# A change to a kernel

A Trainium2 kernel in raw Bass. Each change is traced through the code before it is run; then its result is given, and at the end why.

## The inputs

From the reference program:

~~~python
D_MODEL = 1024
BATCH = 1
SEQ = 512
DEPTH = 1
DEC_BATCH = 8
DEC_SEQ = 8
PAST_LEN = 1024
PAGE_SIZE = 128
GLA_HEADS = 4
GLA_DK = 64
GLA_DV = 128
GLA_GATE_RANK = 16
GLA_TAU = 16.0
GLA_CHUNK = 64
NSA_HEADS = 8
NSA_KV_HEADS = 2
NSA_GROUP = NSA_HEADS // NSA_KV_HEADS
NSA_HD = 64
CMP_LEN = 32
CMP_STRIDE = 16
SEL_BLOCK = 64
N_SEL = 8
WINDOW = 512
NSA_QBLOCK = 128
N_EXPERTS = 32
TOP_K = 4
D_EXPERT = 1024
SWIGLU_LIMIT = 7.0
SWIGLU_ALPHA = 1.702
MOE_BLOCK = 128
RMS_EPS = 1e-6
NEG_INF = -1e30
FORCE_SCORE = 1e4
GLA_QK_WIDTH = GLA_HEADS * GLA_DK
GLA_WIDTH = GLA_HEADS * GLA_DV
NSA_WIDTH = NSA_HEADS * NSA_HD
NSA_KV_WIDTH = 2 * NSA_KV_HEADS * NSA_HD
IN_SPLITS = (GLA_QK_WIDTH, GLA_QK_WIDTH, GLA_WIDTH, GLA_WIDTH, GLA_GATE_RANK,
             NSA_WIDTH, NSA_KV_WIDTH, NSA_KV_WIDTH, NSA_KV_WIDTH, 3 * NSA_HEADS)
D_IN = sum(IN_SPLITS)
MIX_WIDTH = GLA_WIDTH + NSA_WIDTH
kernel_name = "hymba_gla_nsa_moe_adaln_step"
~~~

The reference program's inputs, by name, type and shape:

~~~text
x_prompt: float32 [1, 512, 1024]
x_sample: float32 [8, 8, 1024]
c_prompt: float32 [1, 1024]
c_sample: float32 [8, 1024]
cache_cmp: float32 [1, 80, 128, 2, 2, 64]
cache_sel: float32 [1, 80, 128, 2, 2, 64]
state_win: float32 [1, 8, 512, 2, 2, 64]
state_gla: float32 [1, 8, 4, 64, 128]
page_table: int32 [8, 8]
w_ada: float32 [1, 1024, 6144]
b_ada: float32 [1, 6144]
g_mix: float32 [1, 1024]
g_ffn: float32 [1, 1024]
w_in: float32 [1, 1024, 2856]
w_a2: float32 [1, 16, 256]
b_a: float32 [1, 256]
g_gla: float32 [1, 128]
phi_pe: float32 [1, 2, 32, 64]
phi_w: float32 [1, 2, 2048, 64]
w_out: float32 [1, 1024, 1024]
w_router: float32 [1, 1024, 32]
b_router: float32 [1, 32]
w_gate: float32 [1, 32, 1024, 1024]
b_gate: float32 [1, 32, 1024]
w_up: float32 [1, 32, 1024, 1024]
b_up: float32 [1, 32, 1024]
w_down: float32 [1, 32, 1024, 1024]
b_down: float32 [1, 32, 1024]
g_final: float32 [1024]
~~~

## The kernel

This version passes the check below. Parts that the changes do not touch are left out, as marked.

~~~python
from contextlib import ExitStack
import numpy as np
import concourse.bass as bass
from concourse import mybir
F32 = mybir.dt.float32
F32R = mybir.dt.float32r
BF16 = mybir.dt.bfloat16
I32 = mybir.dt.int32
U32 = mybir.dt.uint32
ALU = mybir.AluOpType
ACT = mybir.ActivationFunctionType
AX = mybir.AxisListType
P = 128
D = 1024
KT = D // P
SEQ = 512
NSEQ, TS = 8, 8
NTOK = SEQ + NSEQ * TS
TILES = [(t * P, P) for t in range(SEQ // P)] + [(SEQ, NSEQ * TS)]
NT = len(TILES)
ST = NT - 1
PAST, PAGE = 1024, 128
GH, DK, DV, GRANK, CHUNK = 4, 64, 128, 16, 64
KVH, GRP, HD = 2, 4, 64
NE, TOPK, DE = 32, 4, 1024
# ... lines 26 to 31 stand in the diff
NEG = -1e30
C_GQ, C_GK, C_GV, C_GR = 0, 256, 512, 1024
C_GA = 1536
# ... lines 35 to 44 left out
def constants():
    p = np.arange(P)[:, None]
    cols, parts, at = {}, [], 0
# ... lines 48 to 82 left out
class Core:
    def __init__(self, nc, ctx, io):
        self.nc, self.ctx, self.io = nc, ctx, io
        self.arena_at = (nc.sbuf_base + 31) // 32 * 32
        self.arena = ctx.enter_context(nc.sbuf_tensor("arena", [P, ARENA], F32))
        self.psum = ctx.enter_context(nc.psum_tensor("banks", [P, 8, 512], F32))
        self.top = 0
        self.sems, self.carried = [], []
    def sem(self, name, carry=False):
# ... lines 92 to 101 left out
    def named(self, name, at, words):
        return self.nc.alloc_sbuf_tensor_at(name, [P, words], F32, offset=self.arena_at + 4 * at)
    def take(self, words):
        at = self.top
        self.top += (words + 7) // 8 * 8
        return self.arena[:, at:at + words]
    def const(self, name):
        at, n = CONST_COLS[name]
        return self.consts[:, at:at + n]
class Programs:
    pass
class Stack:
    def __init__(self, core, at, end, tensor=None):
        self.tensor, self.at, self.end = core.arena if tensor is None else tensor, at, end
    def take(self, words):
        at = self.at
        self.at += (words + 7) // 8 * 8
        assert self.at <= self.end, (self.at, self.end)
        return self.tensor[:, at:at + words]
def linker(engine, sem, count=None):
    count = [0] if count is None else count
    def link(ins):
        count[0] += 1
        ins.then_inc(sem, 1)
        engine.wait_ge(sem, count[0])
    return link
def bcast(ap, dim, n):
    shape = list(ap.shape)
    return ap.unsqueeze(dim).to_broadcast(shape[:dim] + [n] + shape[dim:])
# ... lines 131 to 139 left out
    own = Stack(core, core.z0, core.z0 + 2 * KT * CW)
    core.e1, core.e2, core.cum, core.kend = (own.take(2 * NTOK).rearrange("p (j n) -> p j n", j=2) for _ in range(4))
    core.dec = own.take(32).rearrange("p (j c) -> p j c", j=2)
    core.z_gla = own.at
def project(core):
    nc, io, ps = core.nc, core.io, core.psum
# ... lines 146 to 149 left out
    own = Stack(core, core.z0, ARENA)
    CH = KT * CW
    landing, low, high = (core.named(name, own.at + at * CH, n * CH)
                          for name, at, n in (("w_in_landing", 0, 3), ("w_in_low", 0, 3), ("w_in_high", 3, 2)))
    own.take(3 * CH)
    early = [core.arena[:, own.at + i * 4 * D:own.at + (i + 1) * 4 * D].rearrange("p (k n) -> p k n", k=2) for i in range(4)]
# ... lines 156 to 173 left out
    late = [core.arena[:, i * 2 * D:(i + 1) * 2 * D] for i in range(2)]
# ... lines 175 to 211 left out
    s_dve, s_act = core.sem("dve_p1"), core.sem("act_p1")
    core.s_const = s_const
    core.mod_d = nc.dram_tensor("modulation", [9, 6 * D], F32).ap()
    core.s_modout = core.sem("mod_out", carry=True)
    core.phi = core.arena[:, 0:2 * GAPS * P].rearrange("p (c l n) -> p c l n", c=2, l=GAPS)
    core.s_phi = core.sem("phi_in", carry=True)
# ... lines 218 to 562 left out
            def product(c, t, kt):
                t0, n = TILES[t]
                for j, (h, w) in enumerate(terms(c, kt)):
                    last = pe.matmul(ps[0:n, 4 + t, 0:CW], h[:, kt, t0:t0 + n].bitcast(F32R),
                                     w.bitcast(F32R), start=(kt == 0 and j == 0),
                                     stop=(kt == KT - 1 and j == 2))
                return last
# ... lines 570 to 620 left out
def gla(core):
    nc, io, ps = core.nc, core.io, core.psum
    proj, feat, mix = core.proj, core.feat, core.mix
    ident = core.const("ident")
    own = Stack(core, core.z_gla, core.z1 - 2 * DV - NSEQ * 2 * DV)
    CH = SEQ // CHUNK
# ... lines 627 to 650 left out
    s_dve, s_act = core.sem("dve_p2"), core.sem("act_p2")
    core.s_kvout = core.sem("kv_stored", carry=True)
    core.n_kvout = 0
# ... lines 654 to 656 left out
    PAIRS = [(0, 2 * P), (2 * P, 2 * P), (SEQ, NTOK - SEQ)]
    def qk_ps(p, k):
        bank, at, n = (2 * p + k, 0, PAIRS[p][1]) if p < 2 else (7, 128 * k, PAIRS[p][1])
# ... lines 660 to 665 left out
        bank, i = (e + 2 * (t // 2), t % 2) if t < ST else (4 + e, 0)
# ... lines 667 to 669 left out
        bank, i = (6 + t // 2, t % 2) if t < ST else (4, 0)
        return ps[0:TILES[t][1], bank, 256 * i:256 * i + 256]
    def update_at(c):
        bank = (6 if c < CH // 2 else 0) + c % 2
# ... lines 674 to 676 left out
        bank = (6 if b < NSEQ // 2 else 0) + b % (NSEQ // 2) // 2
        return ps[:, bank, 256 * (b % 2):256 * (b % 2) + 256].rearrange("p (j v) -> p j v", j=2)
    def out_at(t, e):
        bank, i = (2 + 2 * (t // 2) + e, t % 2) if t < ST else (4 + e, 0)
# ... lines 681 to 959 left out
SLOTS = 8
# ... lines 961 to 963 left out
    own = Stack(core, 0, core.z_consts)
    own.take(2 * GAPS * P)
    early = own.take(SLOTS // 2 * 512).rearrange("p (u n) -> p u n", u=SLOTS // 2)
    core.pages = [early[:, i, :] for i in range(SLOTS // 2)]
    core.pe_in = own.take(P)
    core.page_no = own.take(64).bitcast(I32)
    core.r4 = own.take(2 * GH * NT).rearrange("p (a t h) -> p a t h", a=2, t=NT)
    core.keep(core.s_phi)
    core.s_pageno = core.sem("page_numbers_in", carry=True)
    core.s_page = [[core.sem(f"page_in{i}_{u}", carry=True) for u in range(2)] for i in range(SLOTS)]
# ... lines 974 to 982 left out
    own = Stack(core, GQF * NTOK + 2 * SEQ // P * 256, GAF * NTOK, flat)
    core.identb, core.identx, core.causalx = (own.take(P // 2).bitcast(BF16) for _ in range(3))
    core.kzc = own.take(KVH * NCMP_P)
    own = Stack(core, GAF * NTOK + 2 * P, NF * NTOK, flat)
    core.maskb = own.take((P + 256 + 8 + 8 * NCMP_P) // 2).bitcast(BF16)
    core.qs = core.mix[:, ST, 512:1024].rearrange("p (b n) -> p b n", b=NSEQ)
def compress(core):
    nc, io, ps = core.nc, core.io, core.psum
    proj, ident = core.proj, core.const("ident")
    own = Stack(core, core.z0, core.z1)
    NB = NCMP_S
    core.kc = own.take((NSEQ + 1) * NB).rearrange("p (s n) -> p s n", n=NB)
    core.vc = own.take((NSEQ + 1) * P).rearrange("p (s n) -> p s n", n=P)
    kc, vc = core.kc, core.vc
    core.z_att = own.at
    phi, pe_in = core.phi, core.pe_in
    late = own.take(SLOTS // 2 * 512).rearrange("p (u n) -> p u n", u=SLOTS // 2)
    core.pages = pages = core.pages + [late[:, i, :] for i in range(SLOTS // 2)]
# ... lines 1001 to 1004 left out
    part = own.take(2 * 296).rearrange("p (c n) -> p c n", c=2)
# ... lines 1006 to 1019 left out
        src = ps[:, n % 4, :]
# ... lines 1021 to 1212 left out
    core.z_past = core.z1 - 4 * PAST // PAGE * 256 - 64
    top = Stack(core, core.z_past, core.z1)
    core.table = top.take(64).bitcast(I32)
    core.sel = top.take(4 * PAST // PAGE * 256).rearrange("p (u k n) -> p u k n", u=4, k=PAST // PAGE)
    core.win = core.proj[:, 0:ST, 0:SEQ // P * 256].rearrange("p u (k n) -> p u k n", k=SEQ // P)
    core.s_table = core.sem("table2_in", carry=True)
    more = core.feat.rearrange("p i n -> p (i n)")[:, GQF * NTOK:GQF * NTOK + 2 * SEQ // P * 256]
    core.more_win = more.rearrange("p (u k n) -> p u k n", u=2, k=SEQ // P)
    core.s_sel = [core.sem(f"sel_in{i}", carry=True) for i in range(HELD)]
    core.s_win = [core.sem(f"old_win_in{i}", carry=True) for i in range(HELD)]
# ... lines 1223 to 1241 left out
    nc, io, ps = core.nc, core.io, core.psum
    proj, feat, mix, ident, kc, vc = core.proj, core.feat, core.mix, core.const("ident"), core.kc, core.vc
    past_buffers(core)
    own = Stack(core, core.z_att, core.z_past)
    core.gates = own.take(NT * 24).rearrange("p (t n) -> p t n", t=NT)
    core.z_samp = own.at
# ... lines 1248 to 1269 left out
    s_dve = core.sem("dve_p4")
# ... lines 1271 to 1486 left out
    at = core.z1 - 2 * PAST // PAGE * 256
    wout1 = core.arena[:, at:core.z1].rearrange("p (k n) -> p k n", k=KT)
    return wout0, wout1, y0
def sample_attention(core):
    nc, io, ps = core.nc, core.io, core.psum
    proj, feat, mix, ident, kc, vc = core.proj, core.feat, core.mix, core.const("ident"), core.kc, core.vc
    gates, identb, maskb = core.gates, core.identb, core.maskb
    own = Stack(core, core.z_samp, core.z1 - 4 * PAST // PAGE * 256 - 64)
    low = Stack(core, 0, core.z_consts)
# ... lines 1496 to 1514 left out
    core.nsa_d = nsa_d = nc.dram_tensor("nsa_rows", [KVH, GRP, NSEQ, TS, HD], F32).ap()
# ... lines 1516 to 1518 left out
    core.wout0, core.wout1, core.y0 = output_buffers(core)
    wout0, wout1, y0 = core.wout0, core.wout1, core.y0
    core.s_right = [core.sem(f"w_out_right_in{a}", carry=True) for a in range(2)]
# ... lines 1522 to 1536 left out
    core.s_rout = s_rout = [core.sem(f"res_out{u}", carry=True) for u in range(2)]
    s_wo, s_turned, s_kept, s_yp, s_y = (core.sem(n) for n in (
        "w_out_left_in", "mix_turned_ps", "mix_turned", "y_left_ps", "y_left"))
    s_dve = core.sem("dve_p5")
    def evacuate(eng, n, copy):
        kind, i, r = rounds[n]
        src = ps[:, T0 + n % 3, :]
# ... lines 1544 to 1554 left out
    with nc.Block() as block:
# ... lines 1556 to 1728 left out
        def _(pe):
# ... lines 1730 to 1738 left out
            def keys(i):
                for r in range(6):
# ... lines 1741 to 1748 left out
                    for k in range(4):
                        src = past_page(core, b, 4 * q + k)[:, 0:P] if q < 2 else past_window(core, b)[:, k, 0:P]
# ... lines 1751 to 1864 left out
def routing_tables(core):
    words = 3 * 512
    own = Stack(core, 0, words, core.named("routing", core.z_consts - words, words))
    core.xg = own.take(D)
    core.row_of, core.weight_of = own.take(NSLOT).bitcast(I32), own.take(NSLOT)
    core.tokens, core.none = own.take(1).bitcast(I32), own.take(1).bitcast(I32)
    core.blocks = own.take(NSLOT + 5).bitcast(I32)
# ... lines 1872 to 1886 stand in the diff
    cmpk, ek = core.cmpk, core.ek
    dve.memset(ones, 1.0)
    dve.tensor_copy(ek[:, 0:NE], core.const("iota_e"))
# ... lines 1890 to 1895 left out
    link(dve.tensor_tensor(cmpk[one], bcast(oend[one, :], 1, OVER), bcast(core.const("iota_k")[one, 0:OVER], 2, NE),
                           ALU.is_le))
    link(dve.tensor_reduce(ek[one, NE:NSLOT], cmpk[one], AX.X, ALU.add))
    link(dve.tensor_scalar(ek[one, NE:NSLOT], ek[one, NE:NSLOT], float(NE - 1), None, ALU.min))
    for i in range(5):
        link(dve.tensor_scalar(ek[one, NSLOT + i:NSLOT + i + 1], oend[one, NE - 1:NE], float(NE - i), None, ALU.add))
    return dve.tensor_copy(core.blocks[one, :], ek[one, :])
def place_overflow(core, dve, link):
    over, one4, first, oidx, at_over = core.over, core.one4, core.first, core.oidx, core.at_over
    dve.tensor_tensor(core.starts, core.oh, bcast(bcast(core.ostart, 1, TOPK), 1, NT), ALU.mult)
    link(dve.tensor_scalar(one4, over, 1.0, None, ALU.max))
# ... lines 1907 to 1917 stand in the diff
def router_programs(core):
    nc, io, ps = core.nc, core.io, core.psum
    x, mix, ident = core.x, core.mix, core.const("ident")
    routing_tables(core)
    own = Stack(core, core.pf, core.z1)
    core.gate2 = own.take(2 * D).rearrange("p (w n) -> p w n", w=2)
    core.z_moe = own.at
# ... lines 1925 to 1929 left out
    core.w, core.mats, core.s_w = expert_weights(core)
    late = Stack(core, core.z_late, ARENA - N_SPLIT)
# ... lines 1932 to 1951 stand in the diff
    gffn, br, junk = own.take(D), own.take(NE), own.take(D)
    h2 = [own.take(D) for _ in range(2)] + [gffn]
    z_turned = own.at - 416
    small = Stack(core, core.z_moe + LANDING * QK * D + 368, core.z_moe + LANDING * QK * D + 512)
    low4, wt4 = (small.take(2 * TOPK).rearrange("p (t j) -> p t j", j=TOPK) for _ in range(2))
    vals = small.take(2 * TOPK * 3).rearrange("p (m w) -> p m w", w=3)
    wsum, first1 = small.take(NT), small.take(NT)
    own = Stack(core, ARENA - N_SPLIT, ARENA - N_SPLIT + 2 * QK * D)
# ... lines 1960 to 1978 left out
    upper.at = ARENA - 2 * KT * P
# ... lines 1980 to 1984 left out
    THREE = 3 * NE
    y_at = core.z_moe + LANDING * QK * D + 368 + 3 * D
    begin = [core.arena[:, at:at + D] for at in (ARENA - 2 * KT * P, ARENA - KT * P, y_at)]
    core.cmpk = core.arena[:, z_turned:z_turned + OVER * NE].rearrange("p (k e) -> p k e", e=NE)
    core.ek = core.arena[:, z_turned + OVER * NE:z_turned + OVER * NE + NSLOT + 5]
    at_junk = mix[:, 0, :]
    core.h2_d = nc.dram_tensor("h2_rows", [NTOK, D], F32).ap()
    core.ffn_d = nc.dram_tensor("ffn_rows", [NTOK, D], F32).ap()
    core.bias_d = nc.dram_tensor("bias_parts", [NE, D // BQ, 3, 2, BQ], BF16).ap()
    (s_w, s_b, s_rt, s_exps, s_exd, s_mt, s_mta, s_mtd, s_yp, s_res, s_rs, s_h, s_h2o, s_htp, s_ht, s_lp,
     s_lg, s_nv, s_ew, s_ohr, s_rk, s_place, s_tb, s_tab, s_bp, s_bo, s_wb, s_bd) = (core.sem(n) for n in (
# ... lines 1996 to 1999 left out
    s_dve, s_act, s_pool = core.sem("dve_p6"), core.sem("act_p6"), core.sem("pool_p6")
# ... lines 2001 to 2004 left out
    s_expw, s_expwT, s_expwa, s_expwd = (core.sem(n) for n in (
        "expert_weights", "expert_weights_turned", "expert_weights_rounded", "expert_weights_split"))
    s_bs = core.sem("down_bias_split")
    s_in_first, s_half, s_xtp = (core.sem(n) for n in ("first_block_marked", "first_half_ps", "xT_ps"))
    s_bg, s_bga = core.sem("begin_ps"), core.sem("begin_read")
    s_begun = [core.sem(f"begin_out{i}") for i in range(3)]
    part = Programs()
# ... lines 2012 to 2014 left out
    def sync(sp):
# ... lines 2016 to 2021 left out
        def load_x(t):
            t0, n = TILES[t]
            src = io["x_prompt"][0, t0:t0 + n, :] if t < ST else io["x_sample"].rearrange("b t d -> (b t) d")
# ... lines 2025 to 2075 left out
    def tensor(pe):
# ... lines 2077 to 2134 left out
        def first_rows(t):
# ... lines 2136 to 2138 left out
            for kt in range(KT):
                last = pe.matmul(ps[:, 6 + kt // 4, (kt % 4) * P:(kt % 4 + 1) * P], v[0:n, kt, :], in_first[t][0:n, :],
                                 start=(t == 0 and kt % 4 == 0), stop=(t == ST and kt % 4 == 3))
                if t == ST and kt == KT // 2 - 1:
                    last.then_inc(s_half, 1)
            if t == ST:
                last.then_inc(s_xtp, 1)
        def turn_shares(tiles):
            pe.wait_ge(s_expw, tiles[-1] + 1)
            if tiles[0] == 0:
                pe.wait_ge(s_res, NT)
            for t in tiles:
                n = TILES[t][1]
                at = ps[0:THREE, 4, t * P:t * P + n] if t < ST else ps[0:THREE, 5, 128:128 + n]
                last = pe.transpose(at, expw[0:n, t].rearrange("p a e -> p (a e)"), ident[0:n, 0:n])
            last.then_inc(s_expwT, 1)
# ... lines 2155 to 2161 stand in the diff
            for c in range(2):
                last = pe.matmul(ps[0:n, 4 + c, :], expwT[0:THREE, t0:t0 + n].bitcast(F32R),
# ... lines 2164 to 2174 stand in the diff
        for t in range(NT):
            project_out(t, range(KT // 2))
# ... lines 2177 to 2197 left out
    def scalar(act):
# ... lines 2199 to 2204 left out
        def rows_T(t):
            n = TILES[t][1]
            act.wait_ge(s_htp, t + 1)
            act.activation(h2T[:, :, 0:n].rearrange("p (a k) n -> p a k n", a=2),
                           ps[:, 0:2, 0:4 * n].rearrange("p a (k n) -> p a k n", k=4), ACT.Copy).then_inc(s_ht, 1)
        def weights(t):
# ... lines 2211 to 2215 left out
        for t, (t0, n) in enumerate(TILES):
# ... lines 2217 to 2224 left out
            act.activation(stat[0:n, NT + t:NT + t + 1], stat[0:n, t:t + 1], ACT.Sqrt,
                           scale=1.0 / D, bias=core.const("eps")[0:n, :]).then_inc(s_rs, 1)
# ... lines 2227 to 2233 left out
        def copy_shares(t0, n, src, count):
            act.wait_ge(s_expwT, count)
            act.wait_ge(s_h2o, 16 * NT)
# ... lines 2237 to 2247 stand in the diff
            act.dma_start(core.ffn_d[t0:t0 + n, :], begin[b][0:n, :]).then_inc(s_begun[b], 16)
        def shares_T():
            copy_shares(0, SEQ, ps[0:THREE, 4, :], 1)
            copy_shares(SEQ, NTOK - SEQ, ps[0:THREE, 5, 128:128 + NTOK - SEQ], 2)
        return rows_T, weights, shares_T, begin_read
    def vector(dve):
        link = linker(dve, s_dve)
        dve.tensor_copy(beforeb, core.const("before"))
        dve.tensor_copy(onesb, bcast(core.const("one")[:, 0], 1, P)).then_inc(s_wb, 1)
# ... lines 2257 to 2263 stand in the diff
            dve.wait_ge(s_exps if who else s_exp[1], 32 * NSEQ if who else 16)
            if not who:
# ... lines 2266 to 2284 left out
        def shares(t):
# ... lines 2286 to 2291 left out
            dve.tensor_copy(expw[0:n, t, 1:3, :], bcast(expw[0:n, t, 0, :], 1, 2)).then_inc(s_expw, 1)
# ... lines 2293 to 2304 left out
        def place(a, b):
            m = (b - a) * TOPK
            tiles = slice(a * TOPK, b * TOPK)
            r, o, low, w4, v = rank[:, a:b, :], over[:, a:b, :], low4[:, 0:b - a, :], wt4[:, 0:b - a, :], vals[:, 0:m, :]
# ... lines 2309 to 2323 left out
        def split_shares(t0, n, src, count):
            low = slice(NE, 2 * NE)
            dve.wait_ge(s_expwa, count)
            dve.tensor_tensor(expwT[low, t0:t0 + n].bitcast(F32R), src, expwT[low, t0:t0 + n], ALU.subtract).then_inc(s_expwd, 1)
        for t, (t0, n) in enumerate(TILES):
# ... lines 2329 to 2361 left out
            if t == 2:
                dve.wait_ge(s_bs, 1)
                low = slice(2 * NE, THREE)
                dve.tensor_tensor(bsplit[low, :].bitcast(F32R), bdown[low, :], bsplit[low, :], ALU.subtract).then_inc(s_bs, 1)
# ... lines 2366 to 2376 left out
        def shares_low():
            split_shares(0, SEQ, ps[NE:2 * NE, 4, :], 1)
# ... lines 2379 to 2385 stand in the diff
LIMIT, ALPHA = 7.0, 1.702
def is_zero(n):
    return isinstance(n, int) and n == 0
QK = KT // 4
N_SPLIT = 2 * 4 * QK * D + 4 * KT * P
# ... lines 2391 to 2403 left out
RING_Q = 4
COUNT_AT = 16
def output_and_experts(core):
    router = router_programs(core)
# ... lines 2408 to 2410 left out
    split = core.named("split", ARENA - N_SPLIT, N_SPLIT)
    high, rest = [split[:, i * RING_Q * QK * D:(i + 1) * RING_Q * QK * D].rearrange("p (s k n) -> p s k n", s=RING_Q, k=QK)
                  for i in range(2)]
    xh, xl, ah, al = (split[:, n_split - (4 - i) * KT * P:n_split - (3 - i) * KT * P] for i in range(4))
# ... lines 2415 to 2429 left out
    GB, UB, DB, TB = 0, 2, 4, 6
    s_bias = [core.sem(f"bias_in{i}") for i in range(2)]
    s_high, s_rest, s_used = (core.sem(n) for n in ("quarters_rounded", "quarters_split", "quarters_used"))
    s_xg = core.s_xg
    s_xtp, s_begun, s_counted = router.s_xtp, router.s_begun, core.sem("blocks_counted")
    s_ones, s_rowo, s_xh, s_xt = (core.sem(n) for n in ("ones_ready", "weights_taken", "xT_rounded", "xT_split"))
# ... lines 2436 to 2439 left out
    s_ob, s_tab, s_dve = core.sem("overflow_ps"), core.sem("overflow_table"), core.sem("dve_p7")
    s_over = core.sem("overflow_placed")
    dve_count = [0]
# ... lines 2443 to 2457 left out
    def first_of(prev):
        return 8 + 12 * prev
# ... lines 2460 to 2468 left out
    with nc.Block() as block:
# ... lines 2470 to 2524 left out
        def _(pool):
# ... lines 2526 to 2530 left out
            def gather(k):
# ... lines 2532 to 2535 left out
                pool.wait_ge(s_xtp, k)
# ... lines 2537 to 2561 left out
            pool.wait_ge(s_tab, 1)
# ... lines 2563 to 2570 left out
        def _(pe):
            turn_shares, tables, begin_sums = router.tensor(pe)
# ... lines 2573 to 2577 left out
            def product(m, xs, bank, before, some=range(4)):
                for q in some:
                    j = 4 * m + q
                    pe.wait_ge(s_rest, before + q + 1)
                    for i in range(QK):
                        kt = QK * q + i
                        hi = [high[:, ring(j), i, c * 512:(c + 1) * 512] for c in range(2)]
                        lo = [rest[:, ring(j), i, c * 512:(c + 1) * 512] for c in range(2)]
                        terms = [(xs[0], hi[0], 0), (xs[0], hi[1], 1), (xs[0], lo[0], 0), (xs[0], lo[1], 1),
                                 (xs[1], hi[0], 0), (xs[1], hi[1], 1)]
                        for x, wt, c in terms:
                            last = pe.matmul(ps[:, bank + c, :], x[:, kt * P:(kt + 1) * P].bitcast(F32R), wt.bitcast(F32R),
                                             start=(m == 2 and kt == 0 and x is xs[0] and wt is hi[c]),
                                             stop=(kt == KT - 1 and x is xs[1]))
                    last.then_inc(s_used, 1)
            def turn(src, sem):
                v = src.rearrange("s (p k) -> s k p", k=KT)
                for kt in range(KT):
                    last = pe.transpose(ps[:, TB + kt // 4, (kt % 4) * P:(kt % 4 + 1) * P], v[:, kt, :], ident)
                last.then_inc(sem, 1)
            def gate(k, before):
                pe.wait_ge(s_xt, k + 2)
                pe.wait_ge(s_g, k)
                pe.wait_ge(s_u, k)
                start_with_bias(0, k + 1, GB)
                start_with_bias(1, k + 1, UB)
                product(0, (xh, xl), GB, before)
            def up(k, before):
                product(1, (xh, xl), UB, before)
            def turn_rows(k, first=False):
                pe.wait_ge(s_xg, 16 * k)
                if first:
                    pe.wait_ge(s_xt, 2)
                else:
                    pe.wait_ge(s_at, k - 1)
                turn(xg, s_xtp)
            def turn_act(k):
                pe.wait_ge(s_a, k)
                pe.wait_ge(s_xt, k + 2)
                turn(u, s_atp)
            def down(n, done, before, last=False, counted=False):
                pe.wait_ge(s_at, n)
                if is_zero(done):
                    pe.wait_ge(router.s_bga, NT)
                else:
                    pe.wait_ge(s_y, done)
                if counted:
                    pe.wait_ge(s_tab, 1)
# ... lines 2626 to 2628 left out
                    turn(u, s_atp)
                product(2, (ah, al), DB, before, range(2, 4))
            def overflow():
# ... lines 2632 to 2639 stand in the diff
                pe.wait_ge(s_ones, 1)
                pe.wait_ge(router.s_lg, NT)
                pe.wait_ge(router.s_cnt, 1)
                start_with_bias(0, 1, GB)
# ... lines 2644 to 2674 stand in the diff
            first_block()
            step(1, 0)
            with pe.Fori(2, COUNT_AT) as k:
                step(k, k - 1)
            step(COUNT_AT, COUNT_AT - 1, counted=True)
# ... lines 2680 to 2706 left out
        def _(act):
            router_rows_T, weights, shares_T, begin_read = router.scalar(act)
            def high_part(j, prev):
                v, quarter, number = landed(j, prev)
                act.wait_ge(s_w[quarter % LANDING], 16 * (quarter // LANDING + 1) + (0 if prev is None else 32 * prev))
                if prev is None and j < RING_Q:
                    act.wait_ge(router.s_yp, NT)
                    if j == 2:
                        act.wait_ge(s_xtp, 1)
                        act.wait_ge(router.s_bs, 2)
                        act.wait_ge(router.s_h2o, 16 * NT)
                    if j == 3:
                        act.wait_ge(router.s_rk, NT + 1)
                        act.wait_ge(router.s_ew, NT)
                else:
                    act.wait_ge(s_used, number - (RING_Q - 1))
                act.activation(high[:, ring(j)].bitcast(F32R), v, ACT.Copy).then_inc(s_high, 1)
            def rounded(dst, sem):
                act.activation(dst.bitcast(F32R), ps[:, TB:TB + 2, :].rearrange("p b n -> p (b n)"), ACT.Copy).then_inc(sem, 1)
            def rows_T(k):
                act.wait_ge(s_xtp, k + 1)
                rounded(xh, s_xh)
# ... lines 2729 to 2734 left out
            def weigh_last():
                act.wait_ge(s_used, first_of(nb1) + 4)
                act.wait_ge(s_lastrow, 2)
                act.activation(last_y, ps[:, GB:GB + 2, :].rearrange("p b n -> p (b n)"), ACT.Copy, scale=last_weight
                               ).then_inc(s_y, 1)
            def weigh(n, done, used):
# ... lines 2741 to 2747 stand in the diff
                               ).then_inc(s_y, 1)
            def first_rows_T():
                half = KT // 2 * P
                for i, sem in enumerate((router.s_half, s_xtp)):
                    act.wait_ge(sem, 1)
                    act.wait_ge(router.s_bo, 16)
                    act.activation(xh[:, i * half:(i + 1) * half].bitcast(F32R), ps[:, TB + i, :], ACT.Copy).then_inc(s_xh, 1)
            high_part(0, None)
            router_rows_T(ST)
            weights(ST - 1)
# ... lines 2758 to 2791 stand in the diff
                if last:
                    act.wait_ge(s_atp, nb)
                    rounded(xh, s_ah)
                for j in range(1, 3):
                    high_part(j, k)
# ... lines 2797 to 2816 left out
        def _(dve):
            dve.memset(ones, 1.0).then_inc(s_ones, 1)
            take_rank, last_shares, last_places, take_counts, shares_low, table = router.vector(dve)
            def rest_part(j, prev):
                v, _, number = landed(j, prev)
                dve.wait_ge(s_high, number + 1)
                dve.tensor_tensor(rest[:, ring(j)].bitcast(F32R), v, high[:, ring(j)], ALU.subtract).then_inc(s_rest, 1)
            def rest_T(hi, lo, sem, n, out):
                dve.wait_ge(sem, n)
                dve.tensor_tensor(lo.bitcast(F32R), ps[:, TB:TB + 2, :].rearrange("p b n -> p (b n)"), hi, ALU.subtract).then_inc(out, 1)
            def read_gate(k, used):
                dve.wait_ge(s_used, used)
                if is_zero(k):
                    dve.wait_ge(router.s_h2o, 16 * NT)
                else:
                    dve.wait_ge(s_a, k)
                dve.tensor_scalar(g, ps[:, GB:GB + 2, :].rearrange("p b n -> p (b n)"), LIMIT, None, ALU.min).then_inc(s_g, 1)
            def read_up(k, used):
                dve.wait_ge(s_used, used)
                if not is_zero(k):
                    dve.wait_ge(s_atp, k)
                dve.tensor_scalar(u, ps[:, UB:UB + 2, :].rearrange("p b n -> p (b n)"), -LIMIT, LIMIT, ALU.max, ALU.min
                                  ).then_inc(s_u, 1)
            def activate(k):
                dve.wait_ge(s_u, k + 1)
                dve.scalar_tensor_tensor(u, u, 1.0, g, ALU.add, ALU.mult).then_inc(s_t, 1)
                dve.wait_ge(s_t, k + 1)
                dve.wait_ge(s_sig, k + 1)
                dve.tensor_tensor(u, u, s, ALU.mult).then_inc(s_a, 1)
            def first_rest_T():
                half = KT // 2 * P
                for i in range(2):
                    cols = slice(i * half, (i + 1) * half)
                    dve.wait_ge(s_xh, i + 1)
                    dve.tensor_tensor(xl[:, cols].bitcast(F32R), ps[:, TB + i, :], xh[:, cols], ALU.subtract).then_inc(s_xt, 1)
            rest_part(0, None)
            take_rank(ST)
            take_counts()
            first_rest_T()
            dve.wait_ge(router.s_bo, 16)
            rest_part(1, None)
            last_shares()
# ... lines 2859 to 2874 stand in the diff
            def step(k, prev, last=False, count=False):
                at = first_of(prev)
                if count:
                    count_blocks(core, dve, linker(dve, s_dve, dve_count)).then_inc(s_counted, 1)
                    place_overflow(core, dve, linker(dve, s_dve, dve_count)).then_inc(s_over, 1)
                for j in range(4, 7):
                    rest_part(j, prev)
                read_gate(k, at + 4)
                rest_part(7, prev)
                rest_T(ah, al, s_ah, k, s_at)
                for j in range(8, 11):
                    rest_part(j, prev)
# ... lines 2887 to 2893 stand in the diff
                    rest_T(xh, xl, s_xh, k + 3, s_xt)
                rest_part(0, k)
                if last:
                    rest_T(xh, xl, s_ah, nb, s_at)
                for j in range(1, 4):
                    rest_part(j, k)
# ... lines 2900 to 2912 left out
            def sum_up(i, t):
                n = TILES[t][1]
                ft, gate = f[0:n, t, :], gate2[0:n, int(t == ST), :]
# ... lines 2916 to 2929 left out
            dve.wait_ge(router.s_gate2, 16 * (1 + NSEQ))
# ... lines 2931 to 2968 left out
def kernel(**inputs):
# ... lines 2970 to 2973 left out
    for name in INPUTS:
        a = np.ascontiguousarray(inputs[name])
        arrays["in_" + name] = a
        io[name] = nc.dram_tensor("in_" + name, a.shape, mybir.dt.from_np(a.dtype), kind="ExternalInput").ap()
    arrays["consts"] = CONST_ARRAY
    io["consts"] = nc.dram_tensor("consts", CONST_ARRAY.shape, F32, kind="ExternalInput").ap()
    for i, shape in enumerate(OUTPUTS):
        io[f"out_{i}"] = nc.dram_tensor(f"out_{i}", shape, F32, kind="ExternalOutput").ap()
# ... lines 2982 to 2984 left out
~~~

## The check

Each version is built for the chip and then run in the instruction-level simulator with its race detector on. The run must end, and the outputs must be finite and agree with the reference within bounds. A version can fail by a data race, a semaphore race, a deadlock, NaN or inf, wrong values, a read of memory that it has not written, or a refusal by the build. The simulator fills memory that was never written with NaN and refuses most reads of bytes that still belong to an earlier tile.

## Change 1, to the kernel above

~~~diff
--- before.py
+++ after.py
@@ -26,6 +26,7 @@
 BLK = 128
 NSLOT = (NTOK * TOPK + NE * (BLK - 1)) // BLK
 OVER = NSLOT - NE
+WIDE = OVER + 1
 AWAY = 1024
 EPS = 1e-6
 ARENA = 53200
@@ -1872,15 +1873,14 @@
     core.eye, core.unit = own.take(P), own.take(1)
     core.wn, core.over, core.one4, core.first, core.oidx = (
         own.take(NT * TOPK).rearrange("p (t j) -> p t j", t=NT) for _ in range(5))
-    core.ostart, core.token, core.slots = own.take(NE), own.take(NT), own.take(OVER)
+    core.ostart, core.token, core.slots = own.take(NE), own.take(NT), own.take(WIDE)
     core.s_xg = core.sem("rows_gathered")
-def write_table(core, dve, link, k0, k1, bank, parts):
-    src = core.psum[:, bank, 0:(1 + parts) * (k1 - k0)].rearrange("p (w k) -> p w k", w=1 + parts)
+def write_table(core, dve, link, k0, k1, bank, width):
+    src = core.psum[:, bank, 0:3 * width].rearrange("p (w k) -> p w k", w=3)[:, :, 0:k1 - k0]
     weights = core.weight_of[:, k0:k1]
     dve.tensor_scalar(core.tabf[:, k0:k1], src[:, 0, :], float(AWAY), None, ALU.add)
     link(dve.tensor_copy(weights, src[:, 1, :]))
-    if parts == 2:
-        link(dve.tensor_tensor(weights, weights, src[:, 2, :], ALU.add))
+    link(dve.tensor_tensor(weights, weights, src[:, 2, :], ALU.add))
     return dve.tensor_copy(core.row_of[:, k0:k1], core.tabf[:, k0:k1])
 def count_blocks(core, dve, link):
     cnt, nover, oend, ones, ostart = core.cnt, core.nover, core.oend, core.count_ones, core.ostart
@@ -1907,11 +1907,16 @@
     link(dve.tensor_reduce(first, core.starts, AX.X, ALU.add))
     link(dve.scalar_tensor_tensor(oidx, first, -1.0, one4, ALU.add, ALU.add))
     dve.tensor_scalar(one4, over, 1.0, None, ALU.min)
-    link(dve.tensor_tensor(at_over[:, :, :, 0, :], bcast(bcast(core.slots, 1, TOPK), 1, NT), bcast(oidx, 3, OVER), ALU.is_equal))
-    link(dve.tensor_tensor(at_over[:, :, :, 0, :], at_over[:, :, :, 0, :], bcast(one4, 3, OVER), ALU.mult))
-    link(dve.tensor_tensor(at_over[:, :, :, 1, :], at_over[:, :, :, 0, :], bcast(core.wn, 3, OVER), ALU.mult))
-    return dve.tensor_tensor(at_over[:, :, :, 0, :], at_over[:, :, :, 0, :], bcast(bcast(core.token, 2, TOPK), 3, OVER),
-                             ALU.mult)
+    high, low = first, over
+    dve.tensor_copy(high.bitcast(F32R), core.wn)
+    link(dve.tensor_tensor(at_over[:, :, :, 0, :].bitcast(F32R), bcast(bcast(core.slots, 1, TOPK), 1, NT), bcast(oidx, 3, WIDE),
+                           ALU.is_equal))
+    dve.tensor_tensor(low, core.wn, high, ALU.subtract)
+    link(dve.tensor_tensor(at_over[:, :, :, 0, :].bitcast(F32R), at_over[:, :, :, 0, :], bcast(one4, 3, WIDE), ALU.mult))
+    for w, part in ((1, high), (2, low)):
+        link(dve.tensor_tensor(at_over[:, :, :, w, :].bitcast(F32R), at_over[:, :, :, 0, :], bcast(part, 3, WIDE), ALU.mult))
+    return dve.tensor_tensor(at_over[:, :, :, 0, :].bitcast(F32R), at_over[:, :, :, 0, :],
+                             bcast(bcast(core.token, 2, TOPK), 3, WIDE), ALU.mult)
 def gather_rows(core, pool):
     pool.indirect_dma_start(core.xg, None, core.h2_d, bass.IndirectOffsetOnAxis(ap=core.tokens.bitcast(U32), axis=0),
                             bounds_check=NTOK - 1, oob_is_err=False).then_inc(core.s_xg, 16)
@@ -1932,20 +1937,24 @@
     core.at_row = at_row = core.named("slot_rows", late.at, NT * TOPK * P)[:, 0:NT * TOPK * P].rearrange(
         "p (t j r) -> p t j r", t=NT, j=TOPK)
     late.take(NT * TOPK * P)
-    early = Stack(core, late.at, late.at + NT * TOPK * (2 * OVER + NE))
-    core.at_over = late.take(NT * TOPK * 2 * OVER).rearrange("p (t j w k) -> p t j w k", t=NT, j=TOPK, w=2)
-    core.starts = late.take(NT * TOPK * NE).rearrange("p (t j e) -> p t j e", t=NT, j=TOPK)
+    early_words = 1800
+    counted = Stack(core, late.at, late.at + early_words)
+    early = Stack(core, late.at, late.at + early_words)
+    late.take(early_words)
+    core.at_over = core.named("overflow_marks", counted.at, NT * TOPK * 3 * WIDE)[:, 0:NT * TOPK * 3 * WIDE].rearrange(
+        "p (t j w k) -> p t j w k", t=NT, j=TOPK, w=3)
+    counted.take(NT * TOPK * 3 * WIDE)
+    core.starts = counted.take(NT * TOPK * NE).rearrange("p (t j e) -> p t j e", t=NT, j=TOPK)
+    core.count_ones = counted.take(NE)
     core.tabf = late.take(NSLOT)
     core.oh = oh = late.take(NT * TOPK * NE).rearrange("p (t j e) -> p t j e", t=NT, j=TOPK)
-    expw_at = late.at
-    expw = late.take(NT * 3 * NE).rearrange("p (t a e) -> p t a e", t=NT, a=3)
-    core.count_ones = core.arena[:, expw_at:expw_at + NE]
     core.cnt, core.nover, core.oend = (late.take(NE) for _ in range(3))
     wn, over = core.wn, core.over
     bsplit = core.named("down_bias_split", early.at, D)[:, 0:D]
     early.take(D)
     pick, share = (early.take(TOPK * NE).rearrange("p (j e) -> p j e", j=TOPK) for _ in range(2))
     rank = early.take(NT * TOPK).rearrange("p (t j) -> p t j", t=NT)
+    expw = early.take(NT * 3 * NE).rearrange("p (t a e) -> p t a e", t=NT, a=3)
     own.end = core.z_late
     wt = own.take(NT * TOPK).rearrange("p (t j) -> p t j", t=NT)
     wr = own.take(KT * NE).rearrange("p (k n) -> p k n", k=KT)
@@ -2155,7 +2164,7 @@
         def begin_sums(t):
             t0, n = TILES[t]
             if t == 0:
-                pe.wait_ge(s_tab, 1)
+                pe.wait_ge(s_expwd, 2)
                 pe.wait_ge(s_bs, 2)
             else:
                 pe.wait_ge(s_bga, t)
@@ -2164,11 +2173,10 @@
                                  bsplit[0:THREE, c * 512:(c + 1) * 512].bitcast(F32R), start=True, stop=True)
             last.then_inc(s_bg, 1)
         def tables():
-            pe.wait_ge(s_expwd, 2)
             for t, (t0, n) in enumerate(TILES):
                 pe.wait_ge(s_place, min(t, ST - 1) + 1)
                 for j in range(TOPK):
-                    last = pe.matmul(ps[:, 5, 0:3 * NE], at_row[0:n, t, j, :].bitcast(F32R),
+                    last = pe.matmul(ps[:, 6, 0:3 * NE], at_row[0:n, t, j, :].bitcast(F32R),
                                      at_exp[0:n, t * TOPK + j].rearrange("p w e -> p (w e)").bitcast(F32R),
                                      start=(t == 0 and j == 0), stop=(t == NT - 1 and j == TOPK - 1))
             last.then_inc(s_tb, 1)
@@ -2237,11 +2245,11 @@
             act.activation(expwT[0:THREE, t0:t0 + n].bitcast(F32R), src, ACT.Copy).then_inc(s_expwa, 1)
         def begin_read(t):
             t0, n = TILES[t]
-            b = min(t, 2)
+            b = (0, 1, 2, 0, 2)[t]
             act.wait_ge(s_bg, t + 1)
             act.wait_ge(s_h2o, 16 * NT)
             if t > 2:
-                act.wait_ge(s_begun[2], 16 * (t - 2))
+                act.wait_ge(s_begun[b], 16)
             act.activation(begin[b][0:n, :], ps[0:n, 4:6, :].rearrange("p b n -> p (b n)"),
                            ACT.Copy).then_inc(s_bga, 1)
             act.wait_ge(s_bga, t + 1)
@@ -2257,7 +2265,7 @@
         dve.tensor_copy(core.eye, ident)
         dve.tensor_copy(core.unit, core.const("one"))
         dve.tensor_copy(core.token, core.const("token"))
-        dve.tensor_copy(core.slots, core.const("iota_k")[:, 0:OVER])
+        dve.tensor_copy(core.slots, core.const("iota_k")[:, 0:WIDE])
         for m in (rank, wn, oh, over):
             dve.memset(m, 0.0)
         def scales(who, rows):
@@ -2379,7 +2387,7 @@
             split_shares(SEQ, NTOK - SEQ, ps[NE:2 * NE, 5, 128:128 + NTOK - SEQ], 2)
         def table():
             dve.wait_ge(s_tb, 1)
-            write_table(core, dve, link, 0, NE, 5, 2).then_inc(s_tab, 1)
+            write_table(core, dve, link, 0, NE, 6, NE).then_inc(s_tab, 1)
         return take_rank, last_shares, last_places, take_counts, shares_low, table
     part.sync, part.gpsimd, part.tensor, part.scalar, part.vector = sync, gpsimd, tensor, scalar, vector
     return part
@@ -2632,8 +2640,8 @@
                 pe.wait_ge(s_over, 1)
                 for t, (t0, n) in enumerate(TILES):
                     for j in range(TOPK):
-                        last = pe.matmul(ps[:, DB, 0:2 * OVER], core.at_row[0:n, t, j, :],
-                                         core.at_over[0:n, t, j].rearrange("p w k -> p (w k)"),
+                        last = pe.matmul(ps[:, DB, 0:3 * WIDE], core.at_row[0:n, t, j, :].bitcast(F32R),
+                                         core.at_over[0:n, t, j].rearrange("p w k -> p (w k)").bitcast(F32R),
                                          start=(t == 0 and j == 0), stop=(t == NT - 1 and j == TOPK - 1))
                 last.then_inc(s_ob, 1)
             def first_block():
@@ -2644,31 +2652,30 @@
                 start_with_bias(1, 1, UB)
                 pe.wait_ge(s_xt, 1)
                 product(0, (xh, xl), GB, 0, range(2))
-                turn_shares(range(ST))
                 pe.wait_ge(s_xt, 2)
                 product(0, (xh, xl), GB, 0, range(2, 3))
+                tables()
+                product(0, (xh, xl), GB, 0, range(3, 4))
+                turn_shares(range(ST))
                 turn_shares(range(ST, NT))
-                product(0, (xh, xl), GB, 0, range(3, 4))
                 product(1, (xh, xl), UB, 4, range(1))
-                tables()
+                begin_sums(0)
                 product(1, (xh, xl), UB, 4, range(1, 2))
-                begin_sums(0)
+                begin_sums(1)
                 product(1, (xh, xl), UB, 4, range(2, 3))
-                begin_sums(1)
-                product(1, (xh, xl), UB, 4, range(3, 4))
                 begin_sums(2)
                 turn_rows(1, first=True)
+                product(1, (xh, xl), UB, 4, range(3, 4))
+                begin_sums(3)
             def step(k, prev, last=False, counted=False):
                 gate(k, first_of(prev))
                 if is_zero(prev):
-                    begin_sums(3)
+                    begin_sums(4)
                 turn_act(k)
+                up(k, first_of(prev) + 4)
                 if counted:
                     pe.wait_ge(s_y, prev)
                     overflow()
-                up(k, first_of(prev) + 4)
-                if is_zero(prev):
-                    begin_sums(4)
                 if not last:
                     turn_rows(k + 1)
                 down(k, prev, first_of(prev) + 8, last, counted)
@@ -2741,7 +2748,7 @@
                 act.wait_ge(s_used, used)
                 act.wait_ge(s_rowo, 2 * n)
                 if is_zero(done):
-                    act.wait_ge(s_begun[2], 16 * (NT - 2))
+                    act.wait_ge(s_begun[2], 32)
                 else:
                     act.wait_ge(s_yo, 16 * done)
                 act.activation(y, ps[:, DB:DB + 2, :].rearrange("p b n -> p (b n)"), ACT.Copy, scale=weight_out
@@ -2758,34 +2765,31 @@
             high_part(1, None)
             weights(ST)
             first_rows_T()
-            for j in range(2, 4):
+            for j in range(2, 7):
                 high_part(j, None)
             shares_T()
-            for j in range(4, 7):
-                high_part(j, None)
             sigmoid(0)
             high_part(7, None)
+            begin_read(0)
             high_part(0, 0)
-            begin_read(0)
+            begin_read(1)
             high_part(1, 0)
-            begin_read(1)
-            high_part(2, 0)
             begin_read(2)
             rows_T(1)
+            high_part(2, 0)
+            begin_read(3)
             high_part(3, 0)
             def step(k, prev, last=False):
                 for j in range(4, 8):
                     high_part(j, prev)
                 sigmoid(k)
                 if is_zero(prev):
-                    begin_read(3)
+                    begin_read(4)
                     for i in range(2):
-                        act.wait_ge(s_begun[i], 16)
+                        act.wait_ge(s_begun[i], 32 - 16 * i)
                 acts_T(k)
                 for j in range(8, 12):
                     high_part(j, prev)
-                if is_zero(prev):
-                    begin_read(4)
                 if not last:
                     rows_T(k + 1)
                 high_part(0, k)
@@ -2859,16 +2863,17 @@
             rest_part(2, None)
             last_places()
             rest_part(3, None)
+            table()
+            for j in range(4, 6):
+                rest_part(j, None)
             shares_low()
-            for j in range(4, 7):
+            read_gate(0, 4)
+            for j in range(6, 8):
                 rest_part(j, None)
-            read_gate(0, 4)
-            rest_part(7, None)
-            table()
             rest_part(0, 0)
-            read_up(0, 8)
             rest_T(xh, xl, s_xh, 3, s_xt)
             rest_part(1, 0)
+            read_up(0, 8)
             activate(0)
             for j in range(2, 4):
                 rest_part(j, 0)
@@ -2887,7 +2892,7 @@
                 read_up(k, at + 8)
                 if count:
                     dve.wait_ge(s_ob, 1)
-                    write_table(core, dve, linker(dve, s_dve, dve_count), NE, NSLOT, DB, 1).then_inc(s_tab, 1)
+                    write_table(core, dve, linker(dve, s_dve, dve_count), NE, NSLOT, DB, WIDE).then_inc(s_tab, 1)
                 activate(k)
                 rest_part(11, prev)
                 if not last:
~~~

### Trace

1. Hunks in diff order.
 - Constants: WIDE = OVER + 1.
 - routing_tables and write_table: `slots` takes WIDE; the table is always read as three parts of `width` columns.
 - place_overflow: marks in F32R, weight split into `high` (in `first`) and `low` (in `over`).
 - router_programs: at_over, starts, count_ones and expw are re-laid in an 1800-word overlay.
 - begin_sums and tables: the s_expwd wait moves to begin_sums, where the s_tab wait is dropped; tables goes from bank 5 to bank 6.
 - begin_read: buffers (0,1,2,0,2), wait on s_begun[b].
 - vector setup and table(): slots from iota_k[:, 0:WIDE]; bank 6.
 - overflow(): F32R matmul, 3*WIDE columns.
 - PE first_block and step: tables, turn_shares, begin_sums, turn_rows and overflow move relative to the products.
 - weigh: s_begun[2] to 32.
 - ACT order: high parts, shares_T, begin_reads and rows_T(1).
 - DVE order: table, shares_low, read_gate, read_up and rest_T. The counted write_table takes width WIDE.

2. Sizes. NTOK = 576, so NSLOT = (2304 + 4064)//128 = 49, OVER = 17, WIDE = 18. `slots` takes 24 words either way. Routing: 1024+56+56+8+8+56+128+8+5*24+32+8+24 = 1528 of 1536. The counted overlay is 20*3*18 = 1080, +640 +32 = 1752 of 1800. The early overlay is 1024 + 128 + 128 + 24 + 480 = 1784 of 1800. `late` formerly took 1320+56+640+480+96 = 2592 and now takes 1800+56+640+96 = 2592. No space fault. The width of the constant iota_k is in left-out lines; the 0:WIDE read cannot be tested.

3. Overlay lifetimes. starts covers words 1080..1719, over share, rank and part of expw; count_ones covers 1720..1751 of expw. They are written in the DVE step with `count`, around block 16. The last reader of expw is turn_shares on PE in first_block, and of bsplit is begin_sums(4) in step 1. DVE's `read_gate(k, at + 4)` waits on s_used from later PE work long before that. TensorE matmuls complete in program order (the Trainium skill, "TensorE: Matmul & The Clock Gate"). Closed.

4. place_overflow. `high` overwrites `first` after the linked oidx instruction that read it. The unlinked writes of one4 and high precede the linked is_equal, and VectorE is strict FIFO, so that wait covers them. `low` overwrites `over`, whose reader (the one4 min) is covered by the same link. `low` and the one4 product come before the link that w = 1 and w = 2 follow. Does the rounded token column lose an integer? tables() already carries its marks in F32R. The weight is high + low, summed by the now unconditional add. All three parts of at_over are written on 128 partitions before `.then_inc(s_over, 1)`. write_table reads 54 columns as (3,18) and keeps 0:17 for slots 32..48. Closed.

5. Bank 6 for tables. Its previous contents are the first block's xT, read by ACT and by DVE's first_rest_T. PE has `pe.wait_ge(s_xt, 2)` before tables(), and DVE's second increment follows both reads. The next writer of bank 6 is turn_rows(1), behind `pe.wait_ge(s_xg, 16 * k)`. The gather needs the row table and the pool queue has `pool.wait_ge(s_tab, 1)`, though the placement of the gather calls is left out. The removed s_expwd wait reappears in begin_sums(0), which covers the ACT and DVE reads of banks 4 and 5.

6. Begin buffers. begin[0] and begin[1] are at ARENA-2*KT*P and ARENA-KT*P, the words of ah and al. t = 3 reuses begin[0] after s_begun[0] >= 16; t = 4 reuses begin[2] after s_begun[2] >= 16. Totals are 32, 16, 32. Before acts_T(1), `32 - 16 * i` gives 32 and 16; weigh waits 32. Counts agree, and each pair of DMAs on one semaphore is serialized.

7. Queue trips, naming product quarters P0.. and high/rest parts h0.. and r0.. .
 PE: P0 P1 P2, tables, P3, turn_shares twice, P4, bs0, P5, bs1, P6, bs2, turn_rows(1), P7, bs3, then gate(1).
 ACT: h2..h6 (h6 needs used 3), shares_T, sigmoid(0), h7 (used 4), br0, h8 (used 5), br1, h9 (used 6), br2, rows_T(1), h10 (used 7), br3, h11 (used 8).
 DVE: r3, table, r4 r5, shares_low, read_gate(0,4), r6 r7 r8, rest_T to xl, r9, read_up(0,8).
 Does it stall? tables needs s_place 4, from last_places ahead of r3. shares_low needs expwT from PE after P3, which needs r3 only. sigmoid(0) needs read_gate at used 4, reached. bs0 needs expwd 2; P5 needs r5; P6 needs r6; all reachable. P7 needs r7, hence h7. No cycle appears.

8. Operand reuse around turn_rows(1). The new order is
 `turn_rows(1, first=True)` then `product(1, (xh, xl), UB, 4, range(3, 4))`.
 P7 has q = 3, QK = 2, so kt = 6 and 7: it reads xh[:, 768:1024] and xl[:, 768:1024] of block 0. turn_rows ends in `turn(xg, s_xtp)`, which raises s_xtp from 1 to 2 on its last transpose, before P7 has run.
 ACT's rows_T(1) is `act.wait_ge(s_xtp, k + 1)`, that is 2, then `rounded(xh, s_xh)`, which rewrites all 1024 columns of xh with block 1. Does any earlier ACT wait cover P7? h9 waits s_used >= 6 and begin_read(2) waits s_bg >= 3, raised by bs2 before P7. P7 is the increment of s_used to 8. The first ACT wait for it is in h11, after rows_T(1).
 Does P7 depend on something after rows_T(1)? It waits s_rest >= 8, from r7 and h7, both earlier. So nothing orders P7's read of xh and ACT's write either way.

9. The same for xl. `rest_T(xh, xl, s_xh, 3, s_xt)` waits only s_xh >= 3, which rows_T(1) supplies, and rewrites xl. Formerly `read_up(0, 8)` stood ahead of it and held used 8; it now stands after r9. DVE's earlier waits, r8 on s_high 9 among them, reach only used 5. xl is unprotected against P7 as well. In the former order P7 preceded turn_rows(1) on PE, so s_xtp 2 implied P7's completion by TensorE order; that edge is gone.

10. Remaining places. In a regular step, up(k) still precedes turn_rows(k + 1) and down uses ah and al, so the fault is confined to the first block. overflow() now follows up(k), and DVE's wait on s_ob follows read_up(k, at + 8): consistent. begin_sums(4) needs bga 4, from begin_read(3) ahead of h11: reachable.

11. Weighing. Sizes, bank 6, semaphore totals and progress hold up on the printed lines. The conflict of PE's P7 with ACT's write of xh, and with DVE's write of xl, is unordered on every schedule and occurs in the first block. Finite wrong values could result, but the unordered access comes first under a race detector. The forecast is a data race on xh, or on xl just after.

Verdict before the run: it fails with a data race (chance of passing: 4 in 100).

### Result

The version failed with a data race.

~~~text
RaceCondition: Single-core race (core 0)
WRITE(split_7202) without proper synchronization with prior op READ(split_7202) which is PE instruction #2739, but this WRITE is only synchronized with PE instructions through #2735.
Prior Instruction I-8367 :  PE Matmult out=[dt.float32@banks_set+1536:[[4096, 128], [1, 512]]] in=[dt.float32r@split_7202_set+10752:[[20480, 128], [1, 512]], dt.float32r@split_7202_set+17152:[[20480, 128], [1, 128]]] start_tensor_calc=False stop_tensor_calc=False tile_size=(128, 128) tile_position=(0, 0) 
Current Instruction I-9705 : ACT Activation wait:S[xT_ps]>=2 out=[dt.float32r@split_7202_set+16384:[[20480, 128], [1, 1024]]] in=[dt.float32@banks_set+3072:[[4096, 128], [1, 1024]], 0, 1, 0] func=ActivationFunctionType.Copy  update:S[xT_rounded]++1
~~~

## Trying a fix

Step 8 found this fault. The prior PE read at split+17152, 768 words past 16384, is `xh` at kt = 6; banks+1536 is UB + 1, so it is P7. ACT's write at split+16384 is `rows_T(1)`, waiting xT_ps >= 2, which reaches only PE #2735, not #2739. Step 9 gives the twin fault on `xl`. P7 must precede that increment; moving `turn_rows(1, first=True)` after it covers both.

~~~diff
--- before.py
+++ after.py
@@ -2665,6 +2665,6 @@
                 product(1, (xh, xl), UB, 4, range(2, 3))
                 begin_sums(2)
+                product(1, (xh, xl), UB, 4, range(3, 4))
                 turn_rows(1, first=True)
-                product(1, (xh, xl), UB, 4, range(3, 4))
                 begin_sums(3)
             def step(k, prev, last=False, counted=False):
~~~

xT_ps can reach 2 only after P7, so `rows_T(1)` follows every read of `xh`, and `rest_T`, waiting on its increment, follows every read of `xl`. P7 needs r7 and h7, and h7 needs used 4; all stand ahead of `rows_T(1)` and `rest_T`, so no wait cycle appears. No count or space changes. What remains is a second fault hidden behind the first, in the gather, the overlay or the overflow table, whose surroundings are partly left out. Chance of passing: 87 in 100.

The patched version passed the check.

The run confirms that the wait on `s_xtp` at 2 now orders the rewriting of `xh` after P7, and `s_xh` carries that on to `xl`; the patched version was not run on a chip. It cures the fault without extra waits. It gives up the change's transposes of block 1 ahead of P7. An `act.wait_ge(s_used, 8)` before `rows_T(1)` would keep them.

## Why change 1 failed

The rule is that a semaphore raised by a compute instruction orders a write after the compute work that precedes its increment in the raising engine's order, not after what follows it. Before the change, P7 stood ahead of `turn_rows(1, first=True)`, so the wait on `s_xtp` covered its reads. A chip would be exposed too: the Trainium skill's architecture page calls unsynchronised concurrent access to the same memory a real hazard. The hazard comes from that page, the rule from the message.

The trace in hindsight. The forecast of the trace was right, and step 8 decided it. One statement in step 3 is incomplete: starts "over share, rank and part of expw" leaves out `pick`, which holds words 1024 to 1151 and so shares 1080 to 1151 with it. In step 8, "The first ACT wait for it is in h11" holds for `s_used` alone; in that version `begin_read(3)` already covers P7 through `s_bg` at 4, but it too comes after `rows_T(1)`. Step 7 and the wait values rest in part on left-out lines, `landed` and `place` among them. The `xl` conflict of step 9 follows from the code but is not named by the message; the patched version does not have it. That version's pass settles, for the simulator, the doubts on `iota_k`, the overlays, bank 6 and progress.

To carry over. When a product is moved behind the transposes that prepare the next block, check that whoever overwrites the product's operands waits, directly or through another engine's increment, on the product's own increment or on one that a later matmul or transpose of TensorE raises, because the transposes' semaphore no longer implies that the product has finished.
